# A change to a kernel

A Trainium2 kernel in raw Bass. Each change is traced through the code before it is run; then its result is given, and at the end why.

## The inputs

From the reference program:

~~~python
D_MODEL = 1024
BATCH = 1
SEQ = 256
DEPTH = 2
N_META = 16
RWKV_HEAD_DIM = 64
RWKV_WIDTH = D_MODEL // 4
RWKV_HEADS = RWKV_WIDTH // RWKV_HEAD_DIM
DECAY_LORA = 32
AAA_LORA = 32
GATE_LORA = 64
DIFF_QK_DIM = 64
DIFF_V_DIM = 2 * DIFF_QK_DIM
DIFF_WIDTH = D_MODEL // 2
DIFF_HEADS = DIFF_WIDTH // DIFF_V_DIM
CONV_WIDTH = D_MODEL - RWKV_WIDTH - DIFF_WIDTH
CONV_K = 3
ROPE_THETA = 500000.0
ROPE_DIM = DIFF_QK_DIM // 4
Q_BLOCK = 128
D_FF = 2816
N_EXPERTS = 8
TOP_K = 2
MOE_BLOCK = 256
N_DENSE = (DEPTH + 1) // 2
N_MOE = DEPTH // 2
NORM_EPS = 1e-6
RWKV_GN_EPS = 64e-5
SUBLN_EPS = 1e-5
NEG_INF = -1e30
RWKV_COLS = 3 * RWKV_WIDTH + DECAY_LORA + AAA_LORA + GATE_LORA
DIFF_COLS = 2 * DIFF_HEADS * 2 * DIFF_QK_DIM + DIFF_HEADS * DIFF_V_DIM
CONV_COLS = 3 * CONV_WIDTH
IN_COLS = RWKV_COLS + DIFF_COLS + CONV_COLS
kernel_name = "hymba_rwkv7_diffattn_shortconv_moe"
~~~

The reference program's inputs, by name, type and shape:

~~~text
x: float32 [1, 256, 1024]
meta_tokens: float32 [16, 1024]
mix_norm_g: float32 [2, 1024]
w_in: float32 [2, 1024, 3200]
tm_mu: float32 [2, 896]
tm_w0: float32 [2, 256]
tm_w_decay_up: float32 [2, 32, 256]
tm_a0: float32 [2, 256]
tm_w_a_up: float32 [2, 32, 256]
tm_w_g_up: float32 [2, 64, 256]
tm_k_k: float32 [2, 256]
tm_k_a: float32 [2, 256]
tm_r_k: float32 [2, 4, 64]
tm_gn_g: float32 [2, 256]
tm_gn_b: float32 [2, 256]
da_q_norm_g: float32 [2, 64]
da_k_norm_g: float32 [2, 64]
da_lambda_q1: float32 [2, 64]
da_lambda_k1: float32 [2, 64]
da_lambda_q2: float32 [2, 64]
da_lambda_k2: float32 [2, 64]
da_subln_g: float32 [2, 128]
sc_conv_w: float32 [2, 3, 256]
w_out: float32 [2, 1024, 1024]
ffn_norm_g: float32 [2, 1024]
ffn_w_gate: float32 [1, 1024, 2816]
ffn_w_up: float32 [1, 1024, 2816]
ffn_w_down: float32 [1, 2816, 1024]
router_w: float32 [1, 1024, 8]
moe_w_gate: float32 [1, 8, 1024, 2816]
moe_w_up: float32 [1, 8, 1024, 2816]
moe_w_down: float32 [1, 8, 2816, 1024]
~~~

## The kernel

This version passes the check below. Parts that the changes do not touch are left out, as marked.

~~~python
import math
from collections import namedtuple
from contextlib import ExitStack
import numpy as np
import concourse.bass as bass
from concourse import mybir
F32 = mybir.dt.float32
F32R = mybir.dt.float32r
I32 = mybir.dt.int32
U32 = mybir.dt.uint32
ALU = mybir.AluOpType
ACT = mybir.ActivationFunctionType
AXX = mybir.AxisListType.X
P = 128
D = 1024
DC = D // P
SEQ = 256
META = 16
T = SEQ + META
TILES = [(0, 128), (128, 128), (256, 16)]
DEPTH = 2
HR, NR = 4, 64
RW = HR * NR
HD, DK = 4, 64
# ... lines 25 to 29 left out
NCH = IN_COLS // P
RWKV_CH, Q_CH, K_CH, V_CH, BG_CH, CG_CH, U_CH = 0, 7, 11, 15, 19, 21, 23
LAM_INIT = [0.8 - 0.6 * math.exp(-0.3 * i) for i in range(DEPTH)]
NORM_EPS, GN_EPS, SUB_EPS = 1e-6, 64e-5, 1e-5
CH = 32
NCHUNK = -(-T // CH)
E_HALF = math.exp(-0.5)
CAP = 96
# ... lines 38 to 41 left out
BIG_RING = 6
# ... lines 43 to 46 left out
(MIXG, FFNG, MU, W0, A0, KK, KA, RK, GNG, GNB, QG, KG, SUBG, CONV, LAMQ, LAMK) = (
    0, 8, 16, 23, 25, 27, 29, 31, 33, 35, 37, 38, 39, 40, 46, 47)
CONSTS = ["ident", "ones", "blk", "rope", "m16t", "m16", "moff", "m32s", "m32i", "causal", "tri"]
# ... lines 50 to 65 left out
    rope = np.zeros((P, P))
# ... lines 67 to 81 left out
def build(nc, A, out):
    ctx = ExitStack()
    with ctx:
# ... lines 85 to 88 left out
        ps = ctx.enter_context(nc.psum_tensor("ps", [P, 8, 512], F32))
        hT = sb("hT", [P, DC, T])
        hnT = sb("hnT", [P, DC, T])
# ... lines 92 to 97 left out
        C = namedtuple("Tables", CONSTS)(*(cst[:, P * k:P * k + P] for k in range(len(CONSTS))))
        o = P * len(CONSTS)
        cosT, sinT, resetT = (cst[:, o + k * T:o + (k + 1) * T] for k in range(3))
        iotaT = cst[:, o + 3 * T:o + 3 * T + wide]
        epsT = sb("epsT", [P, 3])
        msT = sb("msT", [P, 4 * T])
        rsT = sb("rsT", [P, 4 * T])
        small = sb("small", [P, 64])
        router = sb("router", [P, DC, NE])
        ARENA = 33216
        arena_at = nc.sbuf_base
        arena = sb("arena", [P, ARENA])
        used = [0]
        def carve(*shape):
            n = int(np.prod(shape))
            v = arena[:, used[0]:used[0] + n]
            used[0] += n
            assert used[0] <= ARENA, used[0]
            if len(shape) == 1:
                return v
            names = "abcd"[:len(shape)]
            return v.rearrange(f"p ({' '.join(names)}) -> p {' '.join(names)}",
                               **{n: s for n, s in zip(names, shape)})
        projT = carve(NCH, T + 2)
        sqT = carve(DC, T)
# ... lines 123 to 126 left out
        eT, cumT, PtT, AtT, KtT, KhT, aT, gT, kkT, bT, BtT, RtT, bonusT, kks = (carve(2, T) for _ in range(14))
        cvT = kks
        tokAV = carve(3, 2, 256)
        tokBK = carve(2, 2, 256)
        mark = used[0]
        m16, mt16, moff, m2, mt2, ntm, qm = (carve(4, P) for _ in range(7))
        rbm, rkm = ([carve(4, P), carve(4, P), carve(4, TILES[2][1])] for _ in range(2))
        wT = carve(2, T)
        nv = carve(256)
        zTok = carve(3, 256)
# ... lines 137 to 149 stand in the diff
            o = used[0]
            carve(int(np.prod(shape)))
            return nc.alloc_sbuf_tensor_at(name, [P, *shape], F32R, offset=arena_at + 4 * o)
        used[0] = 0
        big = carve(BIG_RING - SMALL_RING, SLOT)
        w_hi, w_lo = carve_parts("w_hi", PARTS, SLOT), carve_parts("w_lo", PARTS, SLOT)
        mark = used[0]
# ... lines 157 to 160 left out
        used[0] = mark
# ... lines 162 to 167 left out
        hnTok = carve(3, D)
# ... lines 169 to 178 left out
        stat = sb("stat", [P, 2, 6])
# ... lines 180 to 201 left out
        slot_of, prior, filled = [], [], [0] * BIG_RING
# ... lines 203 to 220 left out
        S = sems(
# ... lines 222 to 227 left out
            "tok_mm", "tok_ready", "mat_mm", "mat_ev", "lvl_mm", "lvl_act", "lvl_dve", "q1_ready",
# ... lines 229 to 235 stand in the diff
            "hi_ready", "lo_ready", "parts_used", "xd_hi_ready", "xd_lo_ready",
# ... lines 237 to 252 left out
        def vc(l, k, n=1):
            return vcol[:, l * ROWS + k:l * ROWS + k + n]
        def bc(ap, n):
            return ap.unsqueeze(1).broadcast_to([ap.shape[0], n, ap.shape[1]])
        def tail(ap, n):
            return ap.unsqueeze(len(ap.shape)).broadcast_to(list(ap.shape) + [n])
        def cur(c0, n=1):
            return projT[:, c0:c0 + n, 2:T + 2]
        def prev(c0, k, n=1):
# ... lines 262 to 268 stand in the diff
            sp.dma_start(cst[:], A["consts"]).then_inc(S.consts_in, 16)
            sp.dma_start(xTok[0:META, 0, :], A["meta_tokens"]).then_inc(S.x_in, 16)
            sp.dma_start(xTok[META:P, 0, :], A["x"][0, 0:P - META, :]).then_inc(S.x_in, 16)
            sp.dma_start(xTok[:, 1, :], A["x"][0, P - META:2 * P - META, :]).then_inc(S.x_in, 16)
            sp.dma_start(xTok[0:META, 2, :], A["x"][0, 2 * P - META:SEQ, :]).then_inc(S.x_in, 16)
            k = 0
            for stage in (mixer_loads(0),
                          ffn_loads(A["ffn_w_gate"][0], A["ffn_w_up"][0], A["ffn_w_down"][0]),
                          mixer_loads(1)):
                for src, width in stage:
# ... lines 279 to 283 left out
                    dst = slot(s)[:, 0:width].rearrange("p (c n) -> p c n", c=src.shape[1])
                    sp.dma_start(dst, src).then_inc(loaded[s], 16)
                    k += 1
            def item_loads(i, expert, first, end):
                pieces = list(ffn_loads(*(A[n][0, expert] for n in ("moe_w_gate", "moe_w_up", "moe_w_down"))))
                for j in range(first, end):
# ... lines 290 to 293 left out
                    dst = slot(j % BIG_RING).rearrange("p (c n) -> p c n", c=src.shape[1])
# ... lines 295 to 309 left out
            for i, (dst, rows) in enumerate(((out[0, 0:P - META, :], (META, P)),
                                             (out[0, P - META:2 * P - META, :], (0, P)),
# ... lines 312 to 318 stand in the diff
            done = [0]
            def step(ins):
# ... lines 321 to 326 stand in the diff
                pool.wait_ge(S.h_ready, DC * (2 * l + 1))
                pool.memset(projT[:, :, 0:2], 0.0).then_inc(S.pads_zero, 1)
                pool.wait_ge(S.pads_zero, l + 1)
                pool.wait_ge(S.proj_act, 13 * l + 4)
# ... lines 331 to 336 stand in the diff
                for j in range(3):
                    for c in range(2):
                        ins = pool.tensor_scalar((cvT if j else oT[:, 6:8, :])[:, c, :], prev(CG_CH + c, 2 - j)[:, 0, :],
                                                 vc(l, CONV + 2 * j + c), None, ALU.mult)
                        if c == 1:
                            step(ins)
# ... lines 343 to 352 stand in the diff
                b = l * ROWS
# ... lines 354 to 383 left out
            def root(banks, n, scale, eps):
                act.activation(msT[:, 0:n * T].rearrange("p (c t) -> p c t", c=n), ps[:, banks:banks + n, 0:T],
                               ACT.Sqrt, scale=scale, bias=epsT[:, eps:eps + 1]).then_inc(S.root_ready, 1)
# ... lines 387 to 394 left out
            def rwkv_lora_out(l):
                act.wait_ge(S.vhalf_ready, DEPTH)
                for k, dst in ((0, eT), (1, aT)):
                    act.wait_ge(S.lora_mm, 3 * l + k + 1)
                    for p in range(2):
                        act.activation(dst[:, p, :], ps[:, 2 + 2 * k + p, 0:T], ACT.Tanh, scale=0.5,
                                       bias=vhalf[:, l, 2 * k + p:2 * k + p + 1]).then_inc(S.lora_out, 1)
                act.wait_ge(S.lora_mm, 3 * l + 3)
                act.activation(gT, ps[:, 6:8, 0:T], ACT.Copy).then_inc(S.lora_out, 1)
            def rwkv_exp(l):
                act.wait_ge(S.decay_ready, l + 1)
                act.activation(PtT, cumT, ACT.Exp, scale=-1.0).then_inc(S.exp_ready, 1)
                act.activation(AtT, AtT, ACT.Exp, scale=-1.0).then_inc(S.exp_ready, 1)
                act.activation(KtT, cumT, ACT.Exp).then_inc(S.exp_ready, 1)
                act.activation(KhT[:, :, 0:256], KhT[:, :, 0:256], ACT.Exp).then_inc(S.exp_ready, 1)
# ... lines 410 to 416 stand in the diff
                                       ACT.Copy).then_inc(S.tok_ready, 1)
            def rwkv_levels(l, i):
                t0, n = TILES[i]
                g = 3 * l + i
                at = lvl(LVM, l, i)
                def copy(dst, bank, need):
# ... lines 423 to 480 stand in the diff
                act.wait_ge(loaded[slot_no], value)
                if parts is not None:
                    act.wait_ge(S.parts_used, parts)
                act.activation(w_hi[:, g % PARTS, :], slot(slot_no), ACT.Copy).then_inc(S.hi_ready, 1)
# ... lines 485 to 487 left out
            for l in range(DEPTH):
# ... lines 489 to 496 left out
                for n in range(0, NCH, 2):
                    act.wait_ge(S.proj_mm, NCH * l + n + 1)
                    act.activation(projT[:, n, 2:T + 2], ps[:, 0, 0:T], ACT.Copy).then_inc(S.proj_act, 1)
# ... lines 500 to 503 left out
                    if n == 16:
# ... lines 505 to 515 stand in the diff
                    norm_root(1)
                    dense_high(1)
                    dense_high(2)
                    for c in range(DC):
                        act.wait_ge(S.hn_ready, DC + c + 1)
                        act.activation(xd_hi[:, c, :], hnT[:, c, :], ACT.Copy).then_inc(S.xd_hi_ready, 1)
# ... lines 522 to 565 left out
            with act.Fori(0, n_items) as i:
                for j in range(FFNN):
# ... lines 568 to 578 left out
                    if j % 2 and 1 <= s <= FC // 2:
                        act.wait_ge(S.ht_mm, i * (FC // 2) + s)
                        act.activation(hm_hi[:, 2 * s - 2:2 * s, :],
                                       ps[:, 4 + (s - 1) % 2, 0:2 * CAP].rearrange("p (c t) -> p c t", c=2),
                                       ACT.Copy).then_inc(S.hm_hi_ready, 1)
                act.wait_ge(S.parts_used, i * FFNN + 2 * FFNN)
                for z in range(2):
                    act.activation(y_hi[0:CAP, 512 * z:512 * z + 512], ps[0:CAP, 6 + z, :], ACT.Copy,
                                   scale=gslot[0:CAP, :]).then_inc(S.y_hi_ready, 1)
                item_high(i + 1, PARTS - 1)
                gathered_high(i + 1)
# ... lines 590 to 596 stand in the diff
            def step(ins):
                done[0] += 1
                ins.then_inc(S.dve_chain, 1)
                dve.wait_ge(S.dve_chain, done[0])
            def inverse(k, n):
                dve.wait_ge(S.root_ready, k)
                dve.reciprocal(rsT[:, 0:n * T], msT[:, 0:n * T]).then_inc(S.rs_ready, 1)
                dve.wait_ge(S.rs_ready, k)
            def rs(n):
                return rsT[:, 0:n * T].rearrange("p (c t) -> p c t", c=n)
# ... lines 607 to 615 left out
            R, K, V = hxT[:, 0:2, :], hxT[:, 2:4, :], hxT[:, 4:6, :]
# ... lines 617 to 679 left out
            def masked(dst, bank, mask, n):
                for q in range(2):
                    ins = dve.tensor_tensor(dst[0:n, q::2, 0:n],
                                            ps[0:n, bank + q, 0:256].rearrange("p (a t) -> p a t", a=2)[:, :, 0:n],
                                            bc(mask[0:n, 0:n], 2), ALU.mult)
                ins.then_inc(S.mat_ev, 1)
# ... lines 686 to 706 stand in the diff
                    if have:
# ... lines 708 to 721 stand in the diff
                    i, r, n = c // 4, CH * (c % 4), min(CH, T - CH * c)
                    if c == 0:
                        dve.tensor_copy(uTok[0:n, 0, :], zTok[0:n, 0, :]).then_inc(S.u_ready, 1)
                    else:
                        dve.wait_ge(S.u_mm, 8 * l + c)
# ... lines 727 to 738 stand in the diff
                    else:
                        step(dve.tensor_tensor(pst, stT[:, c], tail(PtT[:, :, CH * c + CH - 1], NR), ALU.mult))
# ... lines 741 to 773 stand in the diff
# ... lines 774 to 776 left out
                    dve.wait_ge(S.p_ready, 24 * l + 2 * u + 2)
# ... lines 778 to 782 left out
                    dve.scalar_tensor_tensor(out=pd[0:n, b, 0:m], in0=prob[0:n, b, 0, 0:m], scalar=stat[0:n, b, 2:3],
                                             in1=scaled[0:n, 0:m], op0=ALU.mult,
                                             op1=ALU.subtract).then_inc(S.pd_ready, 1)
                def turned(u):
# ... lines 787 to 807 stand in the diff
# ... lines 808 to 830 left out
            for l in range(DEPTH):
                norm(2 * l, MIXG)
                for n in range(1, NCH, 2):
# ... lines 834 to 845 stand in the diff
# ... lines 846 to 939 left out
            with dve.Fori(0, n_items) as i:
# ... lines 941 to 963 left out
                for c in range(DC):
                    dve.wait_ge(S.scat_mm, DC * i + (c + 1))
                    dve.tensor_tensor(hT[:, c, :], ps[:, c % 4, 0:T], hT[:, c, :], ALU.add).then_inc(S.h_item, 1)
# ... lines 967 to 973 stand in the diff
# ... lines 974 to 1011 left out
            def head_sums(bank, x, signal):
                for p in range(x.shape[1]):
                    ins = mm(ps[:, bank + p, 0:T], C.blk, x[:, p, :], start=True, stop=True)
                ins.then_inc(signal, 1)
            def token_rows(l):
# ... lines 1017 to 1023 stand in the diff
                            pe.wait_ge(S.tok_ready, 5 * l + k - 1)
                        for j, z in enumerate((x, y)):
                            for p in range(2):
                                ins = pe.transpose(ps[0:n, bank, 256 * j + P * p:256 * j + P * p + P],
                                                   z[:, p, t0:t0 + n], C.ident)
                        ins.then_inc(S.tok_mm, 1)
                        k += 1
            def matrices(l, i):
                t0, n = TILES[i]
                g = 3 * l + i
                lm, la, ld = lvl(LVM, l, i), lvl(LVA, l, i), lvl(LVD, l, i)
                def products(bank, x, y):
                    for p in range(2):
                        for q in range(2):
                            ins = mm(ps[0:n, bank + q, P * p:P * p + n], x[64 * q:64 * q + 64, p, t0:t0 + n],
                                     y[64 * q:64 * q + 64, p, t0:t0 + n], start=True, stop=True)
                    ins.then_inc(S.mat_mm, 1)
                def quad(bank, x, y):
# ... lines 1042 to 1086 stand in the diff
                             start=True, stop=True)
                ins.then_inc(S.wt_mm, 1)
                for h in range(4):
# ... lines 1090 to 1122 stand in the diff
                    p, q = h // 2, 64 * (h % 2)
                    for i, (t0, n) in enumerate(TILES):
                        mm(ps[q:q + 64, 4 + h, t0:t0 + n], tokAV[0:n, i, 1, 64 * h:64 * h + 64], rkm[i][0:n, h, 0:n],
                           start=i == 0, stop=False, skip_group_check=True)
                        mm(ps[q:q + 64, 4 + h, t0:t0 + n], uTok[0:n, i, 64 * h:64 * h + 64], rbm[i][0:n, h, 0:n],
                           start=False, stop=False, skip_group_check=True)
                    for c in range(1, NCHUNK):
# ... lines 1130 to 1171 stand in the diff
                    h, i = u // 3, u % 3
                    t0, n = TILES[i]
                    pe.wait_ge(S.pd_ready, 12 * l + u + 1)
                    if u:
# ... lines 1176 to 1199 stand in the diff
                ins.then_inc(S.ob_mm, 1)
            def project_out(l):
                pe.wait_ge(S.oa_ready, l + 1)
# ... lines 1203 to 1236 left out
            for l in range(DEPTH):
                if l:
                    norm_sum(2 * l)
                for n in range(NCH):
# ... lines 1241 to 1245 left out
                    if n == 15:
                        pe.wait_ge(S.kk_sq, l + 1)
                        pe.wait_ge(S.lora_out, 5 * l + 5)
                        head_sums(2, kks, S.kk_mm)
# ... lines 1250 to 1261 stand in the diff
                    for j in range(2 * (FC // 2)):
# ... lines 1263 to 1405 left out
~~~

## The check

Each version is built for the chip and then run in the instruction-level simulator with its race detector on. The run must end, and the outputs must be finite and agree with the reference within bounds. A version can fail by a data race, a semaphore race, a deadlock, NaN or inf, wrong values, a read of memory that it has not written, or a refusal by the build. The simulator fills memory that was never written with NaN and refuses most reads of bytes that still belong to an earlier tile.

## Change 1, to the kernel above

~~~diff
--- before.py
+++ after.py
@@ -137,13 +137,13 @@
         uTok = carve(3, 256)
         stT = carve(NCHUNK, 2, NR)
         pst = carve(2, NR)
-        used[0] = mark
-        vTok = carve(3, 512)
-        prob = carve(2, 2, T)
-        pd = carve(2, T)
-        scaled = carve(T)
-        pT = carve(2, 3, T)
-        oat = carve(4, T)
+        vTok = arena[:, 0:3 * 512].rearrange("p (i n) -> p i n", i=3)
+        assert 3 * 512 <= 7 * (T + 2)
+        prob = sqT[:, 4:8, :].rearrange("p (b c) t -> p b c t", b=2)
+        pd = arena[:, V_CH * (T + 2):V_CH * (T + 2) + 2 * T].rearrange("p (b t) -> p b t", b=2)
+        oat = hnT[:, 0:4, :]
+        pT = hnT[:, 4:7, :]
+        scaled = hnT[:, 7, :]
         used[0] = mark
         xTok = carve(3, D)
         def carve_parts(name, *shape):
@@ -229,7 +229,7 @@
             "wt_mm", "wt_act", "nv_ready",
             "u_mm", "u_ready", "st_mm", "st_ready", "y_mm", "y_sb",
             "gn_mm", "gn_cent", "gn_sq", "oa_ready", "oc_ready",
-            "qk_sq", "qk_mm", "qg_ready", "qcos_ready", "rot_mm", "qk_ready",
+            "qk_sq", "qk_mm", "qg_ready", "qcos_ready", "rot_mm", "rot_read", "qk_ready",
             "vt_mm", "vt_ready", "lam_prod", "lam_mm", "lam_exp",
             "sc_mm", "mx_ready", "p_ready", "pd_ready", "pt_mm", "pt_ready", "o_mm", "o_sb", "osq_ready",
             "ob_mm", "ob_ready", "wout_mm",
@@ -262,7 +262,12 @@
             return projT[:, c0:c0 + n, 2 - k:T + 2 - k]
         def lvl(per_tile, l, i):
             return (2 * per_tile[0] + per_tile[1]) * l + per_tile[0] * i
+        def together(one, other):
+            going = [one, other]
+            while going:
+                going = [g for g in going if next(g, "end") != "end"]
         LVM, LVA, LVD = (11, 8), (6, 5), (5, 3)
+        HALVES = 6
         NORMS = 7
         @block.sync
         def _(sp):
@@ -312,7 +317,7 @@
                                              (out[0, 2 * P - META:SEQ, :], (0, META)))):
                 sp.wait_ge(S.out_act, i + 1)
                 sp.wait_ge(S.out_dve, i + 1)
-                sp.dma_start(dst, xTok[rows[0]:rows[1], i, :]).then_inc(S.out_stored, 16)
+                sp.dma_start(dst, hnTok[rows[0]:rows[1], i, :]).then_inc(S.out_stored, 16)
             sp.wait_ge(S.out_stored, 48)
         @block.gpsimd
         def _(pool):
@@ -321,6 +326,10 @@
                 done[0] += 1
                 ins.then_inc(S.pool_chain, 1)
                 pool.wait_ge(S.pool_chain, done[0])
+            def qk_cosine(l, k):
+                pool.wait_ge(S.qg_ready, 8 * l + 4 * k + 4)
+                pool.tensor_tensor(cur(Q_CH + 4 * k, 4), hnT[:, 4 * k:4 * k + 4, :], bc(cosT, 4),
+                                   ALU.mult).then_inc(S.qcos_ready, 1)
             for k, eps in enumerate((NORM_EPS, GN_EPS, SUB_EPS)):
                 pool.memset(epsT[:, k:k + 1], eps).then_inc(S.eps_set, 1)
             for l in range(DEPTH):
@@ -331,6 +340,7 @@
                 pool.wait_ge(S.proj_dve, 12 * l + 3)
                 pool.tensor_tensor(sqT[:, 0:7, :], prev(RWKV_CH, 1, 7), cur(RWKV_CH, 7),
                                    ALU.subtract).then_inc(S.shift_d, 1)
+                qk_cosine(l, 0)
                 pool.wait_ge(S.proj_act, 13 * l + 13)
                 pool.wait_ge(S.proj_dve, 12 * l + 12)
                 step(pool.tensor_tensor(cur(CG_CH, 2), cur(CG_CH, 2), cur(U_CH, 2), ALU.mult))
@@ -343,10 +353,7 @@
                     if j:
                         step(pool.tensor_tensor(oT[:, 6:8, :], oT[:, 6:8, :], cvT, ALU.add))
                 pool.tensor_tensor(oT[:, 6:8, :], oT[:, 6:8, :], cur(BG_CH, 2), ALU.mult).then_inc(S.oc_ready, 1)
-                for c in range(2):
-                    pool.wait_ge(S.qg_ready, 8 * l + 4 * c + 4)
-                    pool.tensor_tensor(cur(Q_CH + 4 * c, 4), hnT[:, 4 * c:4 * c + 4, :], bc(cosT, 4),
-                                       ALU.mult).then_inc(S.qcos_ready, 1)
+                qk_cosine(l, 1)
         @block.scalar
         def _(act):
             def params(q, l):
@@ -410,7 +417,7 @@
             def rwkv_tok(l):
                 k = 0
                 for i, (t0, n) in enumerate(TILES):
-                    for bank, dst in ((2, tokAV), (3, tokBK))[:2 if i < 2 else 1]:
+                    for bank, dst in ((4, tokAV), (5, tokBK))[:2 if i < 2 else 1]:
                         k += 1
                         act.wait_ge(S.tok_mm, 5 * l + k)
                         act.activation(dst[0:n, i], ps[0:n, bank, :].rearrange("p (a b) -> p a b", a=2),
@@ -423,58 +430,91 @@
                     act.wait_ge(S.lvl_mm, at + need)
                     act.activation(dst[0:n, :, 0:n], ps[0:n, bank, :].rearrange("p (h t) -> p h t", h=4)[:, :, 0:n],
                                    ACT.Copy).then_inc(S.lvl_act, 1)
+                yield
                 copy(mt2, 4, 1)
                 copy(m2, 5, 2)
+                yield
                 act.wait_ge(S.q1_ready, g + 1)
                 copy(mt16, 4, 4)
                 copy(m16, 5, 5)
+                yield
                 copy(m2, 5, 7)
+                yield
+                yield
                 if i < 2:
                     copy(mt2, 4, 9)
+                yield
+                yield
                 act.wait_ge(S.wt_mm, 3 * g + 1)
                 act.activation(wT[:, :, t0:t0 + n], ps[:, 4, 0:256].rearrange("p (a t) -> p a t", a=2)[:, :, 0:n],
                                ACT.Copy).then_inc(S.wt_act, 1)
+                yield
                 act.wait_ge(S.wt_mm, 3 * g + 3)
                 act.activation(zTok[0:n, i], ps[0:n, 6, 0:256], ACT.Copy).then_inc(S.wt_act, 1)
+                yield
+            def rwkv(l):
+                rwkv_tok(l)
+                yield
+                for i in range(3):
+                    yield from rwkv_levels(l, i)
+                for c in range(NCHUNK + 4):
+                    yield
+                yield from group_norm(l)
             def group_norm(l):
                 act.wait_ge(S.y_mm, l + 1)
                 act.activation(eT[0:64], ps[0:64, 4:8:2, 0:T], ACT.Copy).then_inc(S.y_sb, 1)
                 act.activation(eT[64:128], ps[64:128, 5:8:2, 0:T], ACT.Copy).then_inc(S.y_sb, 1)
+                yield
                 act.wait_ge(S.gn_cent, l + 1)
                 act.activation(cumT, eT, ACT.Square).then_inc(S.gn_sq, 1)
+                yield
                 act.wait_ge(S.gn_mm, 2 * l + 2)
-                root(2, 2, 1.0 / NR, 1)
+                act.wait_ge(S.rs_ready, NORMS * l + 4)
+                root(6, 2, 1.0 / NR, 1)
+                yield
             def attention(l):
-                for k in range(2):
+                def squares_gains(k):
                     act.activation(sqT[:, 4 * k:4 * k + 4, :], cur(Q_CH + 4 * k, 4), ACT.Square).then_inc(S.qk_sq, 1)
-                for k, g in ((0, QG), (1, KG)):
                     for c in range(4):
                         act.activation(hnT[:, 4 * k + c, :], cur(Q_CH + 4 * k + c)[:, 0, :], ACT.Copy,
-                                       scale=vc(l, g)).then_inc(S.qg_ready, 1)
+                                       scale=vc(l, (QG, KG)[k])).then_inc(S.qg_ready, 1)
+                squares_gains(0)
+                yield
                 for i, (t0, n) in enumerate(TILES):
                     act.wait_ge(S.vt_mm, 3 * l + i + 1)
-                    act.activation(vTok[0:n, i], ps[0:n, 6, :], ACT.Copy).then_inc(S.vt_ready, 1)
+                    act.activation(vTok[0:n, i], ps[0:n, i, :], ACT.Copy).then_inc(S.vt_ready, 1)
+                yield
                 for k in range(2):
                     act.wait_ge(S.qk_mm, 2 * l + k + 1)
-                    act.wait_ge(S.rs_ready, NORMS * l + 3 + k)
-                    root(4 * k, 4, 1.0 / DK, 0)
-                for u in range(12):
-                    h, i = u // 3, u % 3
+                    act.wait_ge(S.rs_ready, NORMS * l + 2 + k)
+                    root(0, 4, 1.0 / DK, 0)
+                    yield
+                    if k == 0:
+                        squares_gains(1)
+                    yield
+                    for c in range(4):
+                        yield
+                for u in range(14):
+                    i = u % 3
                     t0, n = TILES[i]
                     b, m = u % 2, t0 + n
-                    act.wait_ge(S.mx_ready, 12 * l + u + 1)
-                    for c in range(2):
-                        act.activation(prob[0:n, b, c, 0:m], ps[0:n, 2 * b + c, 0:m], ACT.Exp, scale=DK ** -0.5,
-                                       bias=stat[0:n, b, c:c + 1],
-                                       accum_out=stat[0:n, b, 2 + c:3 + c]).then_inc(S.p_ready, 1)
-                    if i == 0 and h:
-                        output(l, h - 1)
-                output(l, 3)
+                    if u < 12:
+                        act.wait_ge(S.mx_ready, 12 * l + u + 1)
+                        for c in range(2):
+                            act.activation(prob[0:n, b, c, 0:m], ps[0:n, c, 0:m], ACT.Exp, scale=DK ** -0.5,
+                                           bias=stat[0:n, b, c:c + 1],
+                                           accum_out=stat[0:n, b, 2 + c:3 + c]).then_inc(S.p_ready, 1)
+                    if u >= 4 and u % 3 == 1:
+                        output(l, u // 3 - 1)
+                    yield
+                    yield
+            def attention_norm(l):
                 act.wait_ge(S.ob_mm, l + 1)
+                act.wait_ge(S.rs_ready, NORMS * l + 5)
                 root(0, 4, 1.0 / P, 2)
             def output(l, h):
                 act.wait_ge(S.o_mm, 4 * l + h + 1)
-                act.activation(oat[:, h, :], ps[:, 7, 0:T], ACT.Copy).then_inc(S.o_sb, 1)
+                act.activation(oat[:, h, :], ps[:, 3, 0:T], ACT.Copy).then_inc(S.o_sb, 1)
                 act.wait_ge(S.o_sb, 4 * l + h + 1)
                 act.activation(sqT[:, h, :], oat[:, h, :], ACT.Square).then_inc(S.osq_ready, 1)
             def high(g, slot_no, value, parts):
@@ -505,11 +545,8 @@
                         rwkv_exp(l)
                         act.wait_ge(S.kk_max, l + 1)
                         act.activation(msT[:, 0:2 * T], msT[:, 0:2 * T], ACT.Sqrt).then_inc(S.root_ready, 1)
-                rwkv_tok(l)
-                for i in range(3):
-                    rwkv_levels(l, i)
-                group_norm(l)
-                attention(l)
+                together(rwkv(l), attention(l))
+                attention_norm(l)
                 squares(2 * l + 1)
                 if l == 0:
                     dense_high(0)
@@ -590,7 +627,7 @@
                 slots_turned(i + 1)
             for i, (t0, n) in enumerate(TILES):
                 act.wait_ge(S.out_mm, 2 * i + 1)
-                act.activation(xTok[0:n, i, 0:512], ps[0:n, 2 * (i % 2), :], ACT.Copy).then_inc(S.out_act, 1)
+                act.activation(hnTok[0:n, i, 0:512], ps[0:n, 2 * (i % 2), :], ACT.Copy).then_inc(S.out_act, 1)
         @block.vector
         def _(dve):
             done = [0]
@@ -686,21 +723,24 @@
             def matrices(l, i):
                 n = TILES[i][1]
                 g = 3 * l + i
-                at = 5 * g
+                at = (2 + HALVES) * g
+                def half(k):
+                    dst, mask = ((ntm, C.m32s), (rbm[i], C.m32i), (rkm[i], C.m32i))[k // 2]
+                    dve.wait_ge(S.mat_mm, at + 3 + k)
+                    dve.tensor_tensor(dst[0:n, k % 2::2, 0:n],
+                                      ps[0:n, 7, 0:256].rearrange("p (a t) -> p a t", a=2)[:, :, 0:n],
+                                      bc(mask[0:n, 0:n], 2), ALU.mult).then_inc(S.mat_ev, 1)
                 dve.wait_ge(S.mat_mm, at + 1)
-                masked(mt16, 2, C.m16t, n)
+                masked(mt16, 4, C.m16t, n)
                 dve.wait_ge(S.mat_mm, at + 2)
-                masked(m16, 4, C.m16, n)
-                masked(moff, 4, C.moff, n)
-                dve.wait_ge(S.mat_ev, 6 * g + 1)
+                masked(m16, 6, C.m16, n)
+                masked(moff, 6, C.moff, n)
+                yield
+                dve.wait_ge(S.mat_ev, (3 + HALVES) * g + 1)
                 dve.tensor_tensor(qm[0:n, :, 0:n], mt16[0:n, :, 0:n], bc(C.ident[0:n, 0:n], 4),
                                   ALU.add).then_inc(S.q1_ready, 1)
-                dve.wait_ge(S.mat_mm, at + 3)
-                masked(ntm, 6, C.m32s, n)
-                dve.wait_ge(S.mat_mm, at + 4)
-                masked(rbm[i], 2, C.m32i, n)
-                dve.wait_ge(S.mat_mm, at + 5)
-                masked(rkm[i], 2, C.m32i, n)
+                half(0)
+                yield
                 lm, ld = lvl(LVM, l, i), lvl(LVD, l, i)
                 def add_to_q(need, have):
                     dve.wait_ge(S.lvl_mm, lm + need)
@@ -708,14 +748,35 @@
                         dve.wait_ge(S.lvl_dve, ld + have)
                     dve.tensor_tensor(qm[0:n, :, 0:n], quad(6, n), qm[0:n, :, 0:n], ALU.add).then_inc(S.lvl_dve, 1)
                 add_to_q(3, 0)
+                half(1)
+                yield
                 add_to_q(6, 1)
+                half(2)
+                yield
                 add_to_q(8, 2)
+                half(3)
+                yield
                 if i < 2:
                     dve.wait_ge(S.lvl_mm, lm + 10)
                     dve.tensor_copy(m16[0:n, :, 0:n], quad(5, n)).then_inc(S.lvl_dve, 1)
+                half(4)
+                yield
+                if i < 2:
                     add_to_q(11, 3)
+                half(5)
+                yield
                 dve.wait_ge(S.wt_mm, 3 * g + 2)
                 dve.tensor_copy(nv[0:n, :], ps[0:n, 5, 0:256]).then_inc(S.nv_ready, 1)
+                yield
+                yield
+            def rwkv(l):
+                yield
+                for i in range(3):
+                    yield from matrices(l, i)
+                yield from chain(l)
+                for h in range(4):
+                    yield
+                yield from group_norm(l)
             def chain(l):
                 dve.wait_ge(S.wt_act, 6 * l + 6)
                 for c in range(NCHUNK):
@@ -727,12 +788,13 @@
                         for q in range(2):
                             u, z = (x[r:r + n, i, :].rearrange("p (a q v) -> p q a v", q=2, v=NR)[:, q]
                                     for x in (uTok, zTok))
-                            ins = dve.tensor_tensor(u, ps[r:r + n, 2 + q, 0:128].rearrange("p (a v) -> p a v", a=2), z,
+                            ins = dve.tensor_tensor(u, ps[r:r + n, 4 + q, 0:128].rearrange("p (a v) -> p a v", a=2), z,
                                                     ALU.add)
                         ins.then_inc(S.u_ready, 1)
                     if c == NCHUNK - 1:
+                        yield
                         break
-                    new = ps[:, 0, 0:2 * NR].rearrange("p (a v) -> p a v", a=2)
+                    new = ps[:, 6, 0:2 * NR].rearrange("p (a v) -> p a v", a=2)
                     if c == 0:
                         dve.wait_ge(S.st_mm, 8 * l + 1)
                         dve.tensor_copy(stT[:, 1], new).then_inc(S.st_ready, 1)
@@ -741,33 +803,55 @@
                         dve.wait_ge(S.st_mm, 8 * l + c + 1)
                         dve.tensor_tensor(stT[:, c + 1], new, pst, ALU.add).then_inc(S.st_ready, 1)
                     dve.wait_ge(S.st_ready, 8 * l + c + 1)
+                    yield
             def group_norm(l):
                 dve.wait_ge(S.gn_mm, 2 * l + 1)
-                dve.scalar_tensor_tensor(out=eT, in0=ps[:, 0:2, 0:T], scalar=-1.0 / NR, in1=eT, op0=ALU.mult,
+                dve.scalar_tensor_tensor(out=eT, in0=ps[:, 4:6, 0:T], scalar=-1.0 / NR, in1=eT, op0=ALU.mult,
                                          op1=ALU.add).then_inc(S.gn_cent, 1)
-                inverse(NORMS * l + 3, 2)
+                yield
+                yield
+                inverse(NORMS * l + 5, 2)
                 step(dve.tensor_tensor(eT, eT, rs(2), ALU.mult))
                 for p in range(2):
                     step(dve.tensor_scalar(eT[:, p, :], eT[:, p, :], vc(l, GNG + p), vc(l, GNB + p), ALU.mult, ALU.add))
                 step(dve.tensor_tensor(eT, eT, bonusT, ALU.add))
                 dve.tensor_tensor(oT[:, 0:2, :], eT, gT, ALU.mult).then_inc(S.oa_ready, 1)
-            def qk_norm_rope(l):
+                yield
+            def qk_norm_rope(l, k):
+                x = cur(Q_CH + 4 * k, 4)
+                y = hnT[:, 4 * k:4 * k + 4, :]
+                dve.wait_ge(S.rot_mm, 2 * l + k + 1)
+                dve.wait_ge(S.qcos_ready, 2 * l + k + 1)
+                dve.tensor_tensor(y, ps[:, 0:4, 0:T], bc(sinT, 4), ALU.mult).then_inc(S.rot_read, 1)
+                dve.wait_ge(S.rot_read, 2 * l + k + 1)
+                step(dve.tensor_tensor(x, x, y, ALU.add))
+                yield
+                dve.wait_ge(S.root_ready, NORMS * l + 3 + k)
+                for c in range(4):
+                    ins = dve.reciprocal(rsT[:, c * T:c * T + T], msT[:, c * T:c * T + T])
+                    if c < 3:
+                        step(ins)
+                    else:
+                        ins.then_inc(S.rs_ready, 1)
+                        dve.wait_ge(S.rs_ready, NORMS * l + 3 + k)
+                    ins = dve.tensor_tensor(x[:, c, :], x[:, c, :], rsT[:, c * T:c * T + T], ALU.mult)
+                    if c == 3:
+                        ins.then_inc(S.qk_ready, 1)
+                    yield
+            def attention(l):
+                yield
+                yield
                 for k in range(2):
-                    x = cur(Q_CH + 4 * k, 4)
-                    y = hnT[:, 4 * k:4 * k + 4, :]
-                    dve.wait_ge(S.rot_mm, 2 * l + k + 1)
-                    dve.wait_ge(S.qcos_ready, 2 * l + k + 1)
-                    step(dve.tensor_tensor(y, ps[:, 4 * k:4 * k + 4, 0:T], bc(sinT, 4), ALU.mult))
-                    step(dve.tensor_tensor(x, x, y, ALU.add))
-                    inverse(NORMS * l + 4 + k, 4)
-                    dve.tensor_tensor(x, x, rs(4), ALU.mult).then_inc(S.qk_ready, 1)
+                    yield
+                    yield from qk_norm_rope(l, k)
+                yield from softmax(l)
             def softmax(l):
                 def maxima(u):
                     i = u % 3
                     t0, n = TILES[i]
                     b, m = u % 2, t0 + n
                     dve.wait_ge(S.sc_mm, 12 * l + u + 1)
-                    step(dve.tensor_reduce(stat[0:n, b, 4:6], ps[0:n, 2 * b:2 * b + 2, 0:m], AXX, ALU.max))
+                    step(dve.tensor_reduce(stat[0:n, b, 4:6], ps[0:n, 0:2, 0:m], AXX, ALU.max))
                     dve.tensor_scalar(stat[0:n, b, 0:2], stat[0:n, b, 4:6], -DK ** -0.5, None,
                                       ALU.mult).then_inc(S.mx_ready, 1)
                 def difference(u):
@@ -787,21 +871,24 @@
                     h, i = u // 3, u % 3
                     t0, n = TILES[i]
                     dve.wait_ge(S.pt_mm, 12 * l + u + 1)
-                    if i == 0 and h >= 2:
-                        dve.wait_ge(S.o_mm, 4 * l + h - 1)
+                    if i == 0 and h >= 1:
+                        dve.wait_ge(S.o_mm, 4 * l + h)
                     w = min(i + 1, 2)
-                    ins = dve.tensor_copy(pT[:, h % 2, 0:w, t0:t0 + n],
-                                          ps[:, 6, :].rearrange("p (k t) -> p k t", t=P)[:, 0:w, 0:n])
+                    ins = dve.tensor_copy(pT[:, 0:w, t0:t0 + n],
+                                          ps[:, 2, :].rearrange("p (k t) -> p k t", t=P)[:, 0:w, 0:n])
                     if i == 2:
-                        ins = dve.tensor_copy(pT[0:n, h % 2, 2, t0:t0 + n], ps[0:n, 6, 2 * P:2 * P + n])
+                        ins = dve.tensor_copy(pT[0:n, 2, t0:t0 + n], ps[0:n, 2, 2 * P:2 * P + n])
                     ins.then_inc(S.pt_ready, 1)
                 for u in range(14):
+                    if u >= 2:
+                        turned(u - 2)
                     if u < 12:
                         maxima(u)
+                    yield
                     if 1 <= u < 13:
                         difference(u - 1)
-                    if u >= 2:
-                        turned(u - 2)
+                    yield
+            def attention_norm(l):
                 inverse(NORMS * l + 6, 4)
                 dve.scalar_tensor_tensor(out=oT[:, 2:6, :], in0=oat, scalar=small[:, 8 + l:9 + l], in1=rs(4),
                                          op0=ALU.mult, op1=ALU.mult).then_inc(S.ob_ready, 1)
@@ -834,12 +921,8 @@
                     dve.wait_ge(S.proj_mm, NCH * l + n + 1)
                     dve.tensor_copy(projT[:, n, 2:T + 2], ps[:, 1, 0:T]).then_inc(S.proj_dve, 1)
                     prep(l, n)
-                for i in range(3):
-                    matrices(l, i)
-                chain(l)
-                group_norm(l)
-                qk_norm_rope(l)
-                softmax(l)
+                together(rwkv(l), attention(l))
+                attention_norm(l)
                 for c in range(DC):
                     dve.wait_ge(S.wout_mm, DC * l + c + 1)
                     dve.tensor_tensor(hT[:, c, :], ps[:, c % 2, 0:T], hT[:, c, :], ALU.add).then_inc(S.h_ready, 1)
@@ -967,7 +1050,7 @@
                 slot_gates(i + 1)
             for i, (t0, n) in enumerate(TILES):
                 dve.wait_ge(S.out_mm, 2 * i + 2)
-                dve.tensor_copy(xTok[0:n, i, 512:1024], ps[0:n, 2 * (i % 2) + 1, :]).then_inc(S.out_dve, 1)
+                dve.tensor_copy(hnTok[0:n, i, 512:1024], ps[0:n, 2 * (i % 2) + 1, :]).then_inc(S.out_dve, 1)
         @block.tensor
         def _(pe):
             mm = pe.matmul
@@ -1017,7 +1100,7 @@
                 V = hxT[:, 4:6, :]
                 k = 0
                 for i, (t0, n) in enumerate(TILES):
-                    for bank, (x, y) in ((2, (AtT, V)), (3, (bT, KhT)))[:2 if i < 2 else 1]:
+                    for bank, (x, y) in ((4, (AtT, V)), (5, (bT, KhT)))[:2 if i < 2 else 1]:
                         if k == 0:
                             pe.wait_ge(S.til_ready, 6 * l + 6)
                         if i:
@@ -1042,45 +1125,62 @@
                     for h in range(4):
                         ins = mm(ps[0:n, bank, P * h:P * h + n], x[0:n, h, 0:n], y[0:n, h, 0:n], start=True, stop=True)
                     ins.then_inc(S.lvl_mm, 1)
-                pe.wait_ge(S.tok_ready, 5 * l + 5)
+                def half(k):
+                    x, y = ((KtT, AtT), (BtT, RtT), (KtT, RtT))[k // 2]
+                    q = k % 2
+                    pe.wait_ge(S.mat_ev, (3 + HALVES) * g + 3 + k)
+                    for p in range(2):
+                        ins = mm(ps[0:n, 7, P * p:P * p + n], x[64 * q:64 * q + 64, p, t0:t0 + n],
+                                 y[64 * q:64 * q + 64, p, t0:t0 + n], start=True, stop=True)
+                    ins.then_inc(S.mat_mm, 1)
                 if i:
                     pe.wait_ge(S.wt_act, 2 * g)
-                    pe.wait_ge(S.mat_ev, 6 * g)
+                    pe.wait_ge(S.mat_ev, (3 + HALVES) * g)
                     pe.wait_ge(S.nv_ready, g)
-                products(2, BtT, AtT)
-                products(4, AtT, BtT)
-                products(6, KtT, AtT)
-                pe.wait_ge(S.mat_ev, 6 * g + 1)
-                products(2, BtT, RtT)
-                pe.wait_ge(S.mat_ev, 6 * g + 3)
+                else:
+                    pe.wait_ge(S.tok_ready, 5 * l + 5)
+                products(4, BtT, AtT)
+                products(6, AtT, BtT)
+                yield
+                pe.wait_ge(S.mat_ev, (3 + HALVES) * g + 3)
                 quad(4, m16, mt16)
                 quad(5, mt16, m16)
-                pe.wait_ge(S.mat_ev, 6 * g + 5)
-                products(2, KtT, RtT)
+                half(0)
+                yield
                 pe.wait_ge(S.q1_ready, g + 1)
                 pe.wait_ge(S.lvl_act, la + 2)
                 quad(6, m2, qm)
                 quad(4, m2, mt2)
                 quad(5, mt2, m2)
+                half(1)
+                yield
                 pe.wait_ge(S.lvl_act, la + 4)
                 pe.wait_ge(S.lvl_dve, ld + 1)
                 quad(6, m16, qm)
                 quad(5, mt16, m16)
+                half(2)
+                yield
                 pe.wait_ge(S.lvl_act, la + 5)
                 pe.wait_ge(S.lvl_dve, ld + 2)
                 quad(6, m2, qm)
+                half(3)
+                yield
+                pe.wait_ge(S.lvl_dve, ld + 3)
                 if i < 2:
-                    pe.wait_ge(S.lvl_dve, ld + 3)
                     for h in range(4):
                         ins = pe.transpose(ps[0:n, 4, P * h:P * h + n], qm[0:n, h, 0:n], C.ident[0:n, 0:n])
                     ins.then_inc(S.lvl_mm, 1)
                     quad(5, moff, qm)
+                half(4)
+                yield
+                if i < 2:
                     pe.wait_ge(S.lvl_act, la + 6)
                     pe.wait_ge(S.lvl_dve, ld + 4)
                     quad(6, mt2, m16)
+                half(5)
+                yield
+                if i < 2:
                     pe.wait_ge(S.lvl_dve, ld + 5)
-                else:
-                    pe.wait_ge(S.lvl_dve, ld + 3)
                 for h in range(4):
                     p, q = h // 2, 64 * (h % 2)
                     ins = mm(ps[q:q + 64, 4, P * p:P * p + n], tokAV[0:n, i, 0, 64 * h:64 * h + 64], qm[0:n, h, 0:n],
@@ -1090,33 +1190,38 @@
                     ins = mm(ps[0:n, 5, 64 * h:64 * h + 64], ntm[0:n, h, 0:n], tokAV[0:n, i, 1, 64 * h:64 * h + 64],
                              start=True, stop=True)
                 ins.then_inc(S.wt_mm, 1)
+                yield
                 pe.wait_ge(S.nv_ready, g + 1)
                 for h in range(4):
                     ins = mm(ps[0:n, 6, 64 * h:64 * h + 64], qm[0:n, h, 0:n], nv[0:n, 64 * h:64 * h + 64],
                              start=True, stop=True)
                 ins.then_inc(S.wt_mm, 1)
+                yield
             def chain(l):
+                pe.wait_ge(S.wt_act, 6 * l + 6)
                 for c in range(NCHUNK):
                     i, r, n = c // 4, CH * (c % 4), min(CH, T - CH * c)
                     if c:
                         pe.wait_ge(S.st_ready, 8 * l + c)
                         for h in range(4):
                             p, q = h // 2, 64 * (h % 2)
-                            ins = mm(ps[r:r + n, 2 + h % 2, 64 * p:64 * p + 64], wT[q:q + 64, p, CH * c:CH * c + n],
+                            ins = mm(ps[r:r + n, 4 + h % 2, 64 * p:64 * p + 64], wT[q:q + 64, p, CH * c:CH * c + n],
                                      stT[q:q + 64, c, p, :], start=True, stop=True)
                         ins.then_inc(S.u_mm, 1)
                     if c == NCHUNK - 1:
+                        yield
                         break
                     for h in range(4):
                         p, q = h // 2, 64 * (h % 2)
-                        mm(ps[q:q + 64, 0, 64 * p:64 * p + 64], tokBK[r:r + n, i, 1, 64 * h:64 * h + 64],
+                        mm(ps[q:q + 64, 6, 64 * p:64 * p + 64], tokBK[r:r + n, i, 1, 64 * h:64 * h + 64],
                            tokAV[r:r + n, i, 1, 64 * h:64 * h + 64], start=p == 0, stop=False, skip_group_check=True)
                     pe.wait_ge(S.u_ready, NCHUNK * l + c + 1)
                     for h in range(4):
                         p, q = h // 2, 64 * (h % 2)
-                        ins = mm(ps[q:q + 64, 0, 64 * p:64 * p + 64], tokBK[r:r + n, i, 0, 64 * h:64 * h + 64],
+                        ins = mm(ps[q:q + 64, 6, 64 * p:64 * p + 64], tokBK[r:r + n, i, 0, 64 * h:64 * h + 64],
                                  uTok[r:r + n, i, 64 * h:64 * h + 64], start=False, stop=True, skip_group_check=True)
                     ins.then_inc(S.st_mm, 1)
+                    yield
             def outputs(l):
                 pe.wait_ge(S.u_ready, NCHUNK * (l + 1))
                 for h in range(4):
@@ -1130,42 +1235,57 @@
                         t0, n = CH * c, min(CH, T - CH * c)
                         ins = mm(ps[q:q + 64, 4 + h, t0:t0 + n], stT[q:q + 64, c, p, :], RtT[q:q + 64, p, t0:t0 + n],
                                  start=False, stop=True, skip_group_check=True)
-                ins.then_inc(S.y_mm, 1)
+                    if h == 3:
+                        ins.then_inc(S.y_mm, 1)
+                    yield
                 pe.wait_ge(S.y_sb, 2 * l + 2)
-                head_sums(0, eT, S.gn_mm)
+                head_sums(4, eT, S.gn_mm)
+                yield
                 pe.wait_ge(S.gn_sq, l + 1)
-                head_sums(2, cumT, S.gn_mm)
+                head_sums(6, cumT, S.gn_mm)
+                yield
+                yield
+            def rwkv(l):
+                token_rows(l)
+                yield
+                for i in range(3):
+                    yield from matrices(l, i)
+                yield from chain(l)
+                yield from outputs(l)
             def attention(l):
+                yield
                 for i, (t0, n) in enumerate(TILES):
-                    if i:
-                        pe.wait_ge(S.vt_ready, 3 * l + i)
-                    else:
-                        pe.wait_ge(S.oa_ready, l + 1)
                     for h in range(4):
-                        ins = pe.transpose(ps[0:n, 6, P * h:P * h + P], cur(V_CH + h)[:, 0, t0:t0 + n], C.ident)
+                        ins = pe.transpose(ps[0:n, i, P * h:P * h + P], cur(V_CH + h)[:, 0, t0:t0 + n], C.ident)
                     ins.then_inc(S.vt_mm, 1)
+                yield
                 for k in range(2):
                     pe.wait_ge(S.qk_sq, 2 * l + k + 1)
-                    if k:
+                    if k == 0:
                         pe.wait_ge(S.vt_ready, 3 * l + 3)
-                    head_sums(4 * k, sqT[:, 4 * k:4 * k + 4, :], S.qk_mm)
-                for k in range(2):
+                    else:
+                        pe.wait_ge(S.rot_read, 2 * l + 1)
+                    head_sums(0, sqT[:, 4 * k:4 * k + 4, :], S.qk_mm)
+                    yield
                     pe.wait_ge(S.qg_ready, 8 * l + 4 * k + 4)
-                    pe.wait_ge(S.root_ready, NORMS * l + 4 + k)
+                    pe.wait_ge(S.root_ready, NORMS * l + 3 + k)
                     for c in range(4):
-                        ins = mm(ps[:, 4 * k + c, 0:T], C.rope, hnT[:, 4 * k + c, :], start=True, stop=True)
+                        ins = mm(ps[:, c, 0:T], C.rope, hnT[:, 4 * k + c, :], start=True, stop=True)
                     ins.then_inc(S.rot_mm, 1)
+                    yield
+                    for c in range(4):
+                        yield
                 def scores(u):
                     h, i = u // 3, u % 3
                     t0, n = TILES[i]
                     b, m = u % 2, t0 + n
-                    if u >= 2:
-                        pe.wait_ge(S.p_ready, 24 * l + 2 * u - 2)
+                    if u >= 1:
+                        pe.wait_ge(S.p_ready, 24 * l + 2 * u)
                     for c in range(2):
                         q = 64 * c
-                        mm(ps[0:n, 2 * b + c, 0:m], projT[q:q + 64, Q_CH + h, 2 + t0:2 + t0 + n],
+                        mm(ps[0:n, c, 0:m], projT[q:q + 64, Q_CH + h, 2 + t0:2 + t0 + n],
                            projT[q:q + 64, K_CH + h, 2:2 + m], start=True, stop=False, skip_group_check=True)
-                        ins = mm(ps[0:n, 2 * b + c, t0:m], C.ident[0:n, 0:n], C.causal[0:n, 0:n],
+                        ins = mm(ps[0:n, c, t0:m], C.ident[0:n, 0:n], C.causal[0:n, 0:n],
                                  start=False, stop=True, skip_group_check=True)
                     ins.then_inc(S.sc_mm, 1)
                 def turn(u):
@@ -1176,24 +1296,27 @@
                         pe.wait_ge(S.pt_ready, 12 * l + u)
                     for k in range(i + 1):
                         k0, kn = TILES[k]
-                        ins = pe.transpose(ps[0:kn, 6, P * k:P * k + n], pd[0:n, u % 2, k0:k0 + kn], C.ident[0:n, 0:n])
+                        ins = pe.transpose(ps[0:kn, 2, P * k:P * k + n], pd[0:n, u % 2, k0:k0 + kn], C.ident[0:n, 0:n])
                     ins.then_inc(S.pt_mm, 1)
                 def values(h):
                     pe.wait_ge(S.pt_ready, 12 * l + 3 * h + 3)
                     if h:
                         pe.wait_ge(S.o_sb, 4 * l + h)
                     for k, (k0, kn) in enumerate(TILES):
-                        ins = mm(ps[:, 7, k0:T], vTok[0:kn, k, P * h:P * h + P], pT[0:kn, h % 2, k, k0:T],
+                        ins = mm(ps[:, 3, k0:T], vTok[0:kn, k, P * h:P * h + P], pT[0:kn, k, k0:T],
                                  start=k == 0, stop=k == 2, skip_group_check=True)
                     ins.then_inc(S.o_mm, 1)
                 pe.wait_ge(S.qk_ready, 2 * l + 2)
                 for u in range(14):
                     if u < 12:
                         scores(u)
+                    if u >= 4 and u % 3 == 1:
+                        values(u // 3 - 1)
+                    yield
                     if 1 <= u < 13:
                         turn(u - 1)
-                    if u >= 3 and u % 3 == 1:
-                        values(u // 3 - 1)
+                    yield
+            def attention_norm(l):
                 pe.wait_ge(S.osq_ready, 4 * l + 4)
                 for h in range(4):
                     ins = mm(ps[:, h, 0:T], C.ones, sqT[:, h, :], start=True, stop=True)
@@ -1250,12 +1373,8 @@
                     if n == 19:
                         pe.wait_ge(S.bonus_pre, l + 1)
                         head_sums(4, bonusT, S.bonus_mm)
-                token_rows(l)
-                for i in range(3):
-                    matrices(l, i)
-                chain(l)
-                outputs(l)
-                attention(l)
+                together(rwkv(l), attention(l))
+                attention_norm(l)
                 project_out(l)
                 norm_sum(2 * l + 1)
                 if l == 0:
~~~

### Trace

1. Hunks in order.
- Carves: `vTok` becomes `arena[:, 0:1536]`, `prob` is `sqT[:,4:8]`, `pd` lies on projT chunks 15 and 16, and `oat`, `pT`, `scaled` are hnT 0:4, 4:7, 7.
- Names: `rot_read`, `together`, `HALVES = 6`.
- Sync and output: the store source and its writers move from xTok to hnTok.
- Pool: cosine k=0 moves before the convolution.
- ACT, DVE, PE: RWKV and attention become generators. RWKV takes banks 4-7, attention 0-3. The last four products become six halves in bank 7. Norm order becomes q, k, group norm, attention.

2. Do the new views fit? vTok needs 1536 columns and projT chunks 0-6 hold 7*274 = 1918. pd needs 544 columns and chunks 15-16 hold 548. prob is 2*2*T in four sqT rows. pT has three rows. They replace carves, so no space grows.

3. Are old contents dead? Chunks 0-6 and the shift difference in sqT feed the RWKV preparation. ACT writes `sqT[0:4]` only after `rwkv_tok`, whose `tok_mm` follows `pe.wait_ge(S.til_ready, 6 * l + 6)`. The printed rows of V are read by PE transposes before scores, and DVE writes pd after `sc_mm`, later on PE. Matmuls complete in program order, so that holds. Pads of channels under vTok and pd are zeroed again for layer 1 after `h_ready` 24.

4. hnT: can `oat` overwrite q data in use? ACT writes oat after `o_mm`, behind `qk_ready` 2l+2, which follows pool's cosine and both `rot_read`. pT and `scaled` are written by DVE after its k=1 rotation, which waited for `rot_mm` and `qcos_ready` 2l+2. The PE, pool and ACT accesses are closed.

5. Align the rounds. RWKV on PE: token rows r0, nine segments per tile r1-r27, chain r28-r36, outputs r37-r40, head sums r41 and r42, blank r43. ACT: r0, 3*9, `NCHUNK + 4` = 13 blanks r28-r40, group norm r41-r43. DVE: r0, 3*9, chain 9, four blanks, group norm r41-r43. All agree.

6. Attention on PE: blank a0, V a1, k=0 sums a2, rotation a3, blanks a4-a7, k=1 a8-a13, then a14+2u and a15+2u. ACT: squares a0, vTok a1, root a2, `squares_gains(1)` a3, four blanks, root a8, a9-a13, then units. DVE: a0, a1, blank a2, rotation a3, four reciprocals a4-a7, again a8-a13, then softmax. These agree as well.

7. Matrix counts. Per tile `mat_mm` is 2+6 = 8 and `mat_ev` 3+6 = 9. Tile g=1: PE waits for `mat_ev` 9, `wt_act` 2, `nv_ready` 1; DVE waits for `mat_mm` 9, 10, then halves 11-16. PE half k waits for `9*g+3+k`, so the preceding half has left bank 7. Last tile g=5 ends at `mat_ev` 54. Quads number 1,2 | 3,4,5 | 6,7 | 8 | 9,10 | 11, matching the copies at 1,2,4,5,7,9 and the adds at 3,6,8,11. For i=2, `ld + 3` is now waited for unconditionally, before bank 6 is reused.

8. Removed full-product waits: who protects ntm, rbm, rkm? PE half 5 waits for `mat_ev` 9g+8, so both ntm halves exist before the `ntm` matmul. rkm's last half is followed on DVE by the chain, and `outputs` waits for the final `u_ready`.

9. Chain banks. PE waits for `wt_act` 6l+6 before bank 6. Trip c=0 writes bank 6 and DVE copies at `st_mm` 1. Trip c=4 waits for `st_ready` 8l+4 before banks 4,5,6. Trip c=8 waits for 8l+8, computes u with n=16 and breaks after a yield. Outputs take banks 4-7, whose DVE reads precede `u_ready` 9(l+1). Each head's accumulation closes inside its segment, so the other generator cannot clear its bits: it uses banks 0-3.

10. Norm numbering. Roots: 7l+3 at a2, 7l+4 at a8, 7l+5 at r43, 7l+6 afterwards. ACT waits for `rs_ready` 7l+2, 3, 4, 5 before overwriting msT. DVE publishes 3 at a7, 4 at a13, 5 at r43. No wait points forward. Banks 0-3 between k=0 and k=1: rotation waits for the root, and the k=1 sums wait for `rot_read` 2l+1.

11. Single score buffer. `scores(u)` waits for `p_ready` 24l+2u, both exponentials of u-1: u=1 needs 2, u=11 needs 22. prob parity is safe because `maxima(u)` is issued after `difference(u-2)`. pd parity: `difference(u)` follows `turned(u-1)`, which waits for that PE transpose. Bank 2: `turn(u)` waits for `pt_ready` 12l+u.

12. Single pT. `turned(3h)` waits for `o_mm` 4l+h, i.e. values(h-1), emitted at u=3h+1, one iteration before DVE's u=3h+2. Could values(0) at u=4 deadlock? It waits for `pt_ready` 3, given by `turned(2)` at the head of DVE's u=4, which needs turn(2) from PE's u=3. At u=13, values(3) and output(3) both run. The cycle is absent.

13. Pool. `qk_cosine(l, 0)` waits for `qg_ready` 8l+4, given at ACT a0, which needs nothing from the convolution in the printed lines. k=1 comes after the convolution and DVE waits for it only at a9.

14. Bank 1 at the start of attention. PE's V transpose i=1 writes it at a1, where it once waited for `oa_ready`. DVE reads chunk 23 from bank 1. ACT's last read of bank 0 is covered by `tok_ready`. For DVE only `til_ready` 6l+6 stands between, and its place within `prep(l, n)` is left out. If it comes in the n=23 preparation, it covers the read; an earlier place would leave a race. The printed lines do not show the latter. Banks 4,5, now used by token rows, were reached before by `products(4, ...)` under that same `til_ready` through `tok_ready`, so their ordering is no weaker.

15. Output through hnTok. ACT and DVE write halves after `out_mm`, behind every PE read of hnTok, and 16 rows remain in tile 2. Other readers of hnTok are in left-out lines.

16. Weighing: no printed count, bank or alias fails. The riskiest new access is the early bank 1 transpose, ordered by `pe.wait_ge(S.til_ready, 6 * l + 6)` provided that increment follows the last projection copy. The forecast is a pass, with a data race as the residual.

Verdict before the run: it passes the check (chance of passing: 79 in 100).

### Result

The version passed the check.

## Why change 1 passed

A near version failed with a data race:

~~~text
RaceCondition: Single-core race (core 0)
WRITE(hnT) without proper synchronization with prior op READ(hnT) which is Pool instruction #11, but this WRITE is only synchronized with Pool instructions through #10.
Prior Instruction I-737 :  PL TensorTensor wait:S[qg_ready]>=4 out=[dt.float32@arena_set+1920:[[33216, 128], [274, 4], [1, 272]]] in=[dt.float32@hnT_set:[[2176, 128], [1, 1088]], dt.float32@cst_set+1408:[[2512, 128], [0, 4], [1, 272]]] op=AluOpType.mult  update:S[qcos_ready]++1
[cut]
~~~

From that version to this one:

~~~diff
--- before.py
+++ after.py
@@ -822,7 +822,7 @@
                 y = hnT[:, 4 * k:4 * k + 4, :]
                 dve.wait_ge(S.rot_mm, 2 * l + k + 1)
+                dve.wait_ge(S.qcos_ready, 2 * l + k + 1)
                 dve.tensor_tensor(y, ps[:, 0:4, 0:T], bc(sinT, 4), ALU.mult).then_inc(S.rot_read, 1)
                 dve.wait_ge(S.rot_read, 2 * l + k + 1)
-                dve.wait_ge(S.qcos_ready, 2 * l + k + 1)
                 step(dve.tensor_tensor(x, x, y, ALU.add))
                 yield
~~~

The most fragile place is the DVE rotation, which overwrites a buffer that the pool engine reads too. `qk_cosine(l, k)` reads `hnT[:, 4 * k:4 * k + 4, :]` on pool, while DVE writes its sine product into the same rows, `y`. PE's rotation matmul also reads them, but `rot_mm` does not order pool's read. The pool read is ordered by `dve.wait_ge(S.qcos_ready, 2 * l + k + 1)`, which stands before the write of `y` here, and also stood before it in the earlier kernel.

The near version placed that wait after the write and before the add. The add stayed ordered behind pool's write of `x`, but the write of `y` did not stay behind pool's read. The message fits: I-737 waits for `qg_ready` 4, reads hnT from its start and writes the arena at 1920 = 7*274 + 2, so it is the cosine with l = 0, k = 0. The WRITE was synchronized only through Pool instruction #10, and the read is #11. The cut message does not print the writer, but the product into `y` is the only write of hnT that stands between the two places of the wait. The rule, from the message and the code, is that a write must be ordered behind the read of every other engine that reads the old bytes, here by a wait that covers that read directly or through other engines' waits.

On a chip. No chip run of this version is shown, and a pass in the simulator leaves that open.

The trace in hindsight. The forecast was right. Steps 4 and 13 came closest: step 4 named `qcos_ready` as waited for in the k=1 rotation, but used it only for `pT` and `scaled`, and neither tested the rotation's own write of `y` against pool's read.

Step 1 is false in "The last four products become six halves": of the five old products two stay whole, and the last three become the six halves.

Step 14 is loose in "V transpose i=1 writes it at a1, where it once waited for `oa_ready`": i=0 had that wait, while i=1 waited for `vt_ready` 3l+1 and stood behind `oa_ready` only through PE's program order.

Step 14 rested on `til_ready` increments in left-out lines, and step 15 on unseen uses of hnTok. The pass settles both doubts for the simulator.

To carry over. When an engine overwrites a buffer in place that several other engines read, as DVE does with `y` here, check that the completion wait for each reader stands before the overwrite, not merely before the next use of that reader's result.
